# Transformer layer with attention, gated recurrence, 32 routed experts and gated embedding

A Trainium2 kernel in Tile, and a series of changes to it. Each change is traced through the code, then its result is given.

The kernel normalises 256 tokens, projects them with weights split into a high and a low F32R part, runs attention and a gated recurrence, and adds the output projection to `h`. A router then gives each of 32 experts up to 64 token slots; tokens are gathered by one-hot matmuls, pass `gate_up`, `hidden` and `down`, and are scattered with their gates into the PSUM tiles `acc`. Weight chunks are listed in `seq` in the order of use; `fill` loads them on the sync queue into slots that `Slots` counts, `need` hands a chunk over, and `used` gives its slot back (`split` does so for a chunk that it splits) and loads the next. `overflow` handles experts with more than 64 tokens under a runtime condition, and a sigmoid gate on the embedding projection `pp` ends the layer. Tile orders readers and writers with semaphores and assigns the slots.

## The inputs

The reference program's inputs, by name, type and shape:

~~~text
x: float32 [1, 256, 1024]
p: float32 [1, 1, 256, 256]
positions: int32 [1, 256]
mix_norm_g: float32 [1, 1024]
w_in: float32 [1, 1024, 3584]
q_norm_g: float32 [1, 64]
k_norm_g: float32 [1, 64]
hgrn_lb_logits: float32 [2, 512]
hgrn_norm_g: float32 [1, 128]
w_out: float32 [1, 1024, 1024]
ffn_norm_g: float32 [1, 1024]
router_w: float32 [1, 1024, 32]
router_b: float32 [1, 32]
expert_w_gate_up: float32 [1, 32, 1024, 2048]
expert_b_gate_up: float32 [1, 32, 2048]
expert_w_down: float32 [1, 32, 1024, 1024]
expert_b_down: float32 [1, 32, 1024]
ple_proj: float32 [1, 256, 1024]
ple_gate: float32 [1, 1024, 1024]
~~~

## The kernel

This version passes the check below. Parts that the changes do not touch are left out, as marked.

~~~python
import math
from collections import deque
from contextlib import ExitStack
import numpy as np
import concourse.bass as bass
import concourse.tile as tile
from concourse import mybir
from concourse._compat import with_exitstack
F32 = mybir.dt.float32
F32R = mybir.dt.float32r
BF = mybir.dt.bfloat16
I32 = mybir.dt.int32
U32 = mybir.dt.uint32
AF = mybir.ActivationFunctionType
OP = mybir.AluOpType
X = mybir.AxisListType.X
D = 1024
T = 256
E = 32
EPS = 1e-6
SLOTS = 64
NEG = -1.0e30
Z_ORDER = ["ka", "fh", "qa", "qh", "va", "ih", "gh"]
STEPS = [[1, 1, 0, 1, 0, 0, 0, 0, 0, 1], [1, 0, 1], [0, 1], [0, 0, 1, 0], [], [], [1, 0, 1, 1, 1, 0], [0], [1, 0, 1,
         0, 0, 1], [0, 0], [0, 1, 1, 0, 0, 1], [1, 0, 1, 1, 0, 0], [0, 1, 0, 1, 1, 0, 0, 1], [0, 0, 1, 1, 0, 1, 1, 0,
         0, 0, 1, 1, 1, 1, 0, 0, 0, 0, 1, 0, 0, 1, 1]]
GATE = [(0, 0), (1, 0), (0, 1), (1, 1)]
POOL_FIRST = [1, 3, 4, 5, 8, 9, 12, 14, 16, 17, 18, 20, 23, 25, 28, 30]
N_SLOTS, N_HIGHS, N_MORE = 19, 12, 2
E_PLE, E_SPILL = 20, 22
def constants():
    P = np.arange(128)
    ident = np.eye(128, dtype=np.float32)
    t = np.arange(256)
    dl = t[:, None] - t[None, :]
    c = ((dl >= 0) & (dl <= 128)).astype(np.float32)
    for dil in (4, 16):
        c += ((dl >= 0) & (dl % dil == 0)).astype(np.float32)
    logc = np.where(c > 0, np.log(np.maximum(c, 1.0)), NEG).astype(np.float32)
    am = np.concatenate([logc[:128, :128], logc[128:]], axis=1)
    hm = []
    for L in (64, 32, 16, 8, 4, 2, 1):
        s, q = P[:, None], P[None, :]
        hm.append((s // (2 * L) == q // (2 * L)) & (s % (2 * L) < L) & (q % (2 * L) >= L))
    hm.append(P[:, None] == P[None, :])
    hm = np.concatenate([m.astype(np.float32) for m in hm], axis=1)
    tri = (P[:, None] < P[None, :]).astype(np.float32)
    half = 8
    inv = (500000.0 ** (-np.arange(half, dtype=np.float32) / np.float32(half))).astype(np.float32)
    inv = np.broadcast_to(inv, (128, 8))
    slot = np.broadcast_to(np.tile(np.arange(1, 65, dtype=np.float32), 2), (128, 128))
    sel = np.zeros((128, 32, 2), np.float32)
    for k in range(128):
        sel[k, k % 32, (k // 32) % 2] = 1.0
    sel = sel.reshape(128, 64)
    scan = np.ones((128, 1024), np.float32)
    scan[:, ::64] = 0.0
    parts = dict(ident=ident, inv=inv, am=am, hm=hm, tri=tri, slot=slot, sel=sel, scan=scan)
    at, off = {}, 0
    for n, a in parts.items():
        at[n] = (off, a.shape[1])
        off += a.shape[1]
    return at, np.ascontiguousarray(np.concatenate([np.asarray(a, np.float32) for a in parts.values()], axis=1))
class Halves:
    def __init__(self, t):
        self.t = t
    def __getitem__(self, i):
        p, j, c = i
        return self.t[j // 2][p, j % 2, c]
class Slots:
    def __init__(self, pool, n):
        self.pools, self.room, self.live = [pool], [n], [0]
    def more(self, pool, n):
        self.pools.append(pool)
        self.room.append(n)
        self.live.append(0)
    def left(self):
        return sum(self.room) - sum(self.live)
    def new(self, shape, dtype, name, raw=False):
        k = len(self.pools) - 1 if raw and self.live[-1] < self.room[-1] else 0
        if self.live[k] >= self.room[k]:
            k = len(self.pools) - 1 - k
        self.live[k] += 1
        assert self.live[k] <= self.room[k], (name, self.live)
        t = self.pools[k].tile(shape, dtype, name=name, tag="s")
        return (t, k) if raw else t
    def free(self, k=1, pool=0):
        self.live[pool] -= k
@with_exitstack
def layer(ctx, tc, A, at):
    nc = tc.nc
    pe, act, dve, pool, sp = nc.tensor, nc.scalar, nc.vector, nc.gpsimd, nc.sync
    pers = ctx.enter_context(tc.tile_pool(name="pers", bufs=1))
    S = Slots(ctx.enter_context(tc.tile_pool(name="slots", bufs=N_SLOTS)), N_SLOTS)
    w_in = A["w_in"][0].rearrange("(j p) n -> p j n", p=128)
    w_out = A["w_out"][0].rearrange("(j p) n -> p j n", p=128)
    p_gate = A["ple_gate"][0].rearrange("(j p) n -> p j n", p=128)
    seq, src = [], {}
    def add(name, hf, w, c=0):
        seq.append((name, hf))
        src[name, hf] = w[:, 4 * hf:4 * hf + 4, c:c + 512]
    Z = {"qa": 0, "ka": 512, "va": 1024, "qh": 1536, "fh": 2048, "ih": 2560, "gh": 3072}
    for n in Z_ORDER:
        for hf in range(2):
            add(n, hf, w_in, Z[n])
    for hf in range(2):
        for n in range(2):
            add(("wo", n), hf, w_out, 512 * n)
    w_gu = A["expert_w_gate_up"][0].rearrange("e (j p) n -> e j p n", p=128)
    w_dn = A["expert_w_down"][0].rearrange("e (j k p) n -> e j p k n", p=128, k=2)
    def expert(kind, e):
        w, n = (w_gu, 8) if kind == "GU" else (w_dn, 4)
        for j in range(n):
            seq.append(((kind, e), j))
            src[(kind, e), j] = w[e, j]
    for e in range(E):
        expert("GU", e)
        if e and e < E - 1:
            expert("D", e - 1)
        if e == E_PLE:
            seq.append(("pj", 0))
            src["pj", 0] = A["ple_proj"][0].rearrange("(j p) n -> p j n", p=128)
    expert("D", E - 2)
    expert("D", E - 1)
    for n, hf in GATE:
        add(("pg", n), hf, p_gate, 512 * n)
    place = {k: i for i, k in enumerate(seq)}
    st = {"next": 0, "raw": 0, "cap": 0, "split": 0, "keep": 0}
    raw, parts, owner = {}, {}, {}
    def fill():
        while st["raw"] < st["cap"] and st["next"] < len(seq) and S.left() > st["keep"]:
            k = seq[st["next"]]
            st["next"] += 1
            st["raw"] += 1
            if k[0][0] == "GU":
                shape = [128, 2048]
            elif k[0][0] == "D" or k[0] == "pj":
                shape = [128, 2, 1024]
            else:
                shape = [128, 4, 512]
            t, at_ = S.new(shape, F32, "raw", True)
            sp.dma_start(t, src[k])
            raw[k] = t, at_
    def cap(n, keep=0):
        st["cap"], st["keep"] = n, keep
        fill()
    def native(k):
        return k[0] == "pj" or k[0][0] in ("GU", "D", "pg")
    def split(k):
        w, at_ = raw.pop(k)
        if native(k):
            parts[k] = (w, at_)
            return
        i = place[k]
        his, los = [], []
        for o in (0, 2):
            hi, lo = (hip.tile([128, 2, 512], F32R, name=a, tag="h") for a in ("hi", "lo"))
            his.append(hi)
            los.append(lo)
            act.activation(hi, w[:, o:o + 2], AF.Copy)
            (pool if i in POOL_FIRST else dve).tensor_tensor(lo, w[:, o:o + 2], hi.bitcast(F32), OP.subtract)
        S.free(1, at_)
        parts[k] = (Halves(his), Halves(los))
    def ahead(name, hf, n):
        i = place[name, hf]
        while st["split"] < min(i + 1 + n, len(seq)):
            split(seq[st["split"]])
            st["split"] += 1
    def need(name, hf):
        ahead(name, hf, 0)
        r = parts.pop((name, hf))
        if native((name, hf)):
            owner[name, hf] = r[1]
        return r
    def used(name, hf, n=1):
        if native((name, hf)):
            S.free(1, owner.pop((name, hf)))
        st["raw"] -= 1
        ahead(name, hf, n)
        fill()
    h = S.new([128, 2, D], F32, "h")
    def const(name, t=None, p=pers, q=sp):
        o, n = at[name]
        if t is None:
            t = p.tile([128, n], F32, name="c_" + name)
        q.dma_start(t, A["consts"][:, o:o + n])
        return t
    for tt in range(2):
        sp.dma_start(h[:, tt, :], A["x"][0, tt * 128:(tt + 1) * 128, :])
    ident = const("ident")
    rows = pers.tile([24, 128], F32, name="rows")
    sp.dma_start(rows[0:8], A["mix_norm_g"].rearrange("o (j p) -> (o j) p", p=128))
    sp.dma_start(rows[8:16], A["ffn_norm_g"].rearrange("o (j p) -> (o j) p", p=128))
    sp.dma_start(rows[16:24], A["hgrn_lb_logits"].rearrange("l (j p) -> (l j) p", p=128))
    gcol = pers.tile([128, 24], F32, name="gcol")
    def lnexp():
        act.preload_act_table_set("natural_log_exp_and_others")
    def rsqrt(y, v, tag):
        n = v.shape[1]
        a = pers.tile([128, n], F32, name="rs_a" + tag)
        b = pers.tile([128, n], F32, name="rs_b" + tag)
        dve.tensor_scalar(a.bitcast(I32), v.bitcast(I32), 1, None, op0=OP.arith_shift_right)
        dve.tensor_scalar(b.bitcast(I32), a.bitcast(I32), -1.0, float(0x5F3759DF), op0=OP.mult, op1=OP.add)
        for k in range(3):
            dve.scalar_tensor_tensor(a, v, -0.5, b, op0=OP.mult, op1=OP.mult)
            dve.tensor_tensor(a, a, b, OP.mult)
            dve.scalar_tensor_tensor(y if k == 2 else b, a, 1.5, b, op0=OP.add, op1=OP.mult)
    def row_rstd(tag):
        ss = pers.tile([128, 2], F32, name="ss" + tag)
        junk = S.new([128, 2, D], F32, "junk")
        for tt in range(2):
            act.activation(junk[:, tt, :], h[:, tt, :], AF.Square, accum_out=ss[:, tt:tt + 1])
        S.free()
        vv = pers.tile([128, 2], F32, name="vv" + tag)
        dve.tensor_scalar(vv, ss, 1.0 / D, EPS, op0=OP.mult, op1=OP.add)
        r = pers.tile([128, 2], F32, name="rstd" + tag)
        rsqrt(r, vv, tag)
        return r
    mx = ExitStack()
    mp = mx.enter_context(tc.tile_pool(name="mix", bufs=1, side="right"))
    hx = ExitStack()
    hip = hx.enter_context(tc.tile_pool(name="highs", bufs=N_HIGHS, side="right"))
    ps = ctx.enter_context(tc.tile_pool(name="psum", bufs=1, space=bass.MemoryType.PSUM))
    def bank():
        return ps.tile([128, 512], F32, name="bk", bufs=4)
    mm = misc = bank
    def pz():
        return ps.tile([128, 1024], F32, name="pz", bufs=2)
# ... lines 229 to 234 left out
    def carve(n):
        o = mt_at[0]
        mt_at[0] += n
        assert mt_at[0] <= 2048
        return mt[:, o:o + n]
# ... lines 240 to 244 left out
    qg = carve(128).rearrange("p (a d) -> p a d", a=2)
    sp.dma_start(qg[:, 0, :], A["q_norm_g"][0:1, :].to_broadcast([128, 64]))
    sp.dma_start(qg[:, 1, :], A["k_norm_g"][0:1, :].to_broadcast([128, 64]))
    hng = carve(128)
    sp.dma_start(hng, A["hgrn_norm_g"][0:1, :].to_broadcast([128, 128]))
    dve.tensor_scalar(hng, hng, 0.5, None, op0=OP.mult)
    pos_i = mp.tile([128, 2], I32, name="pos_i")
    sp.dma_start(pos_i, A["positions"].rearrange("o (t p) -> p (o t)", p=128))
    rw = mp.tile([128, 8, E], F32, name="rw")
    pool.dma_start(rw, A["router_w"][0].rearrange("(j p) e -> p j e", p=128))
    rb = mp.tile([128, E], F32, name="rb")
    pool.dma_start(rb, A["router_b"][0:1, :].to_broadcast([128, E]))
    tri = const("tri", q=pool, p=mp)
    slot = const("slot", q=pool)
    sel2 = const("sel", q=pool)
    p0 = bank()
    pe.transpose(p0[:, :24], rows, ident[:24, :24])
    act.activation(gcol, p0[:, :24], AF.Copy)
    dg = carve(256).rearrange("p (a d) -> p a d", a=2)
    for tt in range(2):
        dve.tensor_scalar(dg[:, tt, :], ident, rstd[:, tt:tt + 1], None, op0=OP.mult)
    for j in range(0, 8, 2):
        b = bank()
        for jj in range(2):
            for tt in range(2):
                pe.matmul(b[:, jj * 256 + tt * 128:jj * 256 + tt * 128 + 128], h[:, tt, (j + jj) * 128:(j + jj) * 128 + 128],
                          dg[:, tt, :], start=True, stop=True)
        for jj in range(2):
            s = b[:, jj * 256:jj * 256 + 256]
            g = gcol[:, j + jj:j + jj + 1]
            act.activation(ahi[:, j + jj, :], s, AF.Copy, scale=g)
            dve.scalar_tensor_tensor(alo[:, j + jj, :], s, g, ahi[:, j + jj, :].bitcast(F32), op0=OP.mult, op1=OP.subtract)
    streams = [deque(), deque()]
    steps = iter(STEPS)
    def step(q):
        while q:
            try:
                next(q[0])
                return
            except StopIteration:
                q.popleft()
    def pump():
        for k in next(steps, ()):
            step(streams[k])
    def drain(*which):
        while any(streams[k] for k in which):
            for k in which:
                step(streams[k])
    def ready(zs):
        for todo, q in ((todo_a, streams[0]), (todo_h, streams[1])):
            while todo and (todo[0][0] is None or todo[0][0] in zs):
                n, f = todo.pop(0)
                q.append(f() if n is None else f(zs[n]))
    def zchunk(name, t, fm):
        for hf in range(2):
            hi, lo = need(name, hf)
            if fm:
                for hh in range(4):
                    o = t[:, hh * 256:hh * 256 + 256]
                    f = slice(hh * 128, hh * 128 + 128)
                    for jj in range(4):
                        j = 4 * hf + jj
                        first = hf == 0 and jj == 0 and hh % 2 == 0
                        last = hf == 1 and jj == 3 and hh % 2 == 1
                        pe.matmul(o, hi[:, jj, f], ahi[:, j, :], start=first, stop=False, skip_group_check=True)
                        pe.matmul(o, hi[:, jj, f], alo[:, j, :], start=False, stop=False, skip_group_check=True)
                        pe.matmul(o, lo[:, jj, f], ahi[:, j, :], start=False, stop=last, skip_group_check=True)
            else:
                for tt in range(2):
                    o = t[:, tt * 512:tt * 512 + 512]
                    s = slice(tt * 128, tt * 128 + 128)
                    for jj in range(4):
                        j = 4 * hf + jj
                        pe.matmul(o, ahi[:, j, s], hi[:, jj, :], start=j == 0, stop=False)
                        pe.matmul(o, ahi[:, j, s], lo[:, jj, :], start=False, stop=False)
                        pe.matmul(o, alo[:, j, s], hi[:, jj, :], start=False, stop=j == 7)
            used(name, hf)
            if hf:
                zs[name] = t
                ready(zs)
            pump()
    cs = mp.tile([128, 2, 2, 8], F32, name="cs")
    def rope_tables():
        pf = mp.tile([128, 2], F32, name="pf")
        dve.tensor_copy(pf, pos_i)
        ang = mp.tile([128, 2, 8], F32, name="ang")
        for tt in range(2):
            dve.tensor_scalar(ang[:, tt, :], inv, pf[:, tt:tt + 1], None, op0=OP.mult)
        n = mp.tile([128, 2, 8], F32, name="n")
        big = 12582912.0
        dve.tensor_scalar(n, ang, 1.0 / (2 * math.pi), big, op0=OP.mult, op1=OP.add)
        dve.tensor_scalar(n, n, big, None, op0=OP.subtract)
        c1, c2 = 6.28125, 0.0019350051879882812
        for c in (c1, c2, 2 * math.pi - c1 - c2):
# ... lines 339 to 341 left out
        hs = mp.tile([128, 2, 8], F32, name="hs")
# ... lines 343 to 347 left out
    lb = mp.tile([128, 2, 4], F32, name="lb")
    def lower_bound():
        l0, l1 = gcol[:, 16:20], gcol[:, 20:24]
        m = mp.tile([128, 4], F32, name="lbm")
        dve.tensor_tensor(m, l0, l1, OP.max)
        e = mp.tile([128, 2, 4], F32, name="lbe")
        dve.tensor_tensor(e[:, 0, :], l0, m, OP.subtract)
        dve.tensor_tensor(e[:, 1, :], l1, m, OP.subtract)
        act.activation(e, e, AF.Exp)
        dve.tensor_tensor(m, e[:, 0, :], e[:, 1, :], OP.add)
        dve.reciprocal(m, m)
        dve.tensor_tensor(lb[:, 0, :], e[:, 0, :], m, OP.mult)
        dve.tensor_scalar(lb[:, 1, :], lb[:, 0, :], -1.0, 1.0, op0=OP.mult, op1=OP.add)
    lower_bound()
    B = {}
# ... lines 363 to 379 left out
    def hgrn_q(p):
        sg = B["W"][0]
        act.activation(sg, p, AF.Tanh, scale=0.5)
        yield
        dve.scalar_tensor_tensor(B["hq"], sg, 1.0, p, op0=OP.add, op1=OP.mult)
        yield
    def hgrn_levels():
# ... lines 387 to 393 left out
        W = B["W"][0]
        W4 = v4(W)
        ends = mp.tile([128, 4], F32, name="ends")
# ... lines 397 to 418 left out
        def scale(L, W):
            v5 = lambda t: t.rearrange("p (n two l) -> p n two l", two=2, l=L)
            Wv, Kv, Qv, Fv = v5(W), v5(hk), v5(hq), v5(hf_)
            if L == 1:
                dve.tensor_copy(Wv[:, :, 0, :], Kv[:, :, 0, :])
                dve.tensor_tensor(Wv[:, :, 1, :], Qv[:, :, 1, :], Fv[:, :, 1, :], OP.mult)
            else:
                dve.tensor_tensor(Wv[:, :, 0, :], Wv[:, :, 0, :], Kv[:, :, 0, :], OP.mult)
                dve.tensor_tensor(Wv[:, :, 1, :], Wv[:, :, 1, :], Qv[:, :, 1, :], OP.mult)
# ... lines 428 to 436 left out
        for li, L in enumerate(levels):
            W = B["W"][(li + 1) % 2]
# ... lines 439 to 458 left out
    def hgrn_gate(p):
        G2 = S.new([128, 2, 1024], F32, "G2")
        B.update(gt=G2[:, 0], oo=G2[:, 1])
        act.activation(B["gt"], p, AF.Tanh, scale=0.5)
        yield
        dve.scalar_tensor_tensor(B["gt"], B["gt"], 1.0, p, op0=OP.add, op1=OP.mult)
        g4 = B["gt"].rearrange("p (a v) -> p a v", v=128)
        dve.tensor_tensor(g4, g4, hng[:, None, :].to_broadcast([128, 8, 128]), OP.mult)
        yield
    def hgrn_out():
# ... lines 469 to 481 left out
        s8 = mp.tile([128, 8], F32, name="os8")
# ... lines 483 to 485 left out
        v8 = mp.tile([128, 8], F32, name="ov8")
        r8 = mp.tile([128, 8], F32, name="or8")
# ... lines 488 to 508 left out
    def put_cat(j, n, b):
        o = B["chi"][:, j:j + n, :].rearrange("p j t -> p (j t)")
        act.activation(o, b[:, :n * 256], AF.Copy)
        dve.tensor_tensor(B["clo"][:, j:j + n, :].rearrange("p j t -> p (j t)"), b[:, :n * 256], o.bitcast(F32), OP.subtract)
    def qk_norm(p, gi, dst, scale):
# ... lines 514 to 517 left out
        s16 = mp.tile([128, 16], F32, name="s16")
        dve.tensor_reduce(s16, sq.rearrange("p (a d) -> p a d", d=64), X, OP.add)
        v16 = mp.tile([128, 16], F32, name="v16")
        dve.tensor_scalar(v16, s16, 1.0 / 64, EPS, op0=OP.mult, op1=OP.add)
        r16 = mp.tile([128, 16], F32, name="r16")
# ... lines 523 to 553 left out
    def attention():
        V = B["V"]
# ... lines 556 to 558 left out
        mx_ = mp.tile([128, 16], F32, name="amx")
        den = mp.tile([128, 16], F32, name="aden")
        rden = mp.tile([128, 16], F32, name="arden")
# ... lines 562 to 607 left out
    def values_read():
        B["vr"] = B.get("vr", 0) + 1
        if B["vr"] == 2:
            S.free()
    def cat():
        if "chi" not in B:
            B["chi"] = S.new([128, 8, T], F32R, "chi")
            B["clo"] = S.new([128, 8, T], F32R, "clo")
    def evac(o, p):
        act.activation(o, p, AF.Copy)
        yield
    def lazy(n):
        if n not in B:
            a, b_ = ("QT", "KT") if n in ("QT", "KT") else ("V", "vh")
            t = S.new([128, 2, 1024], F32, a)
            B.update({a: t[:, 0], b_: t[:, 1]})
        return B[n]
    def q_norm(p):
        yield from qk_norm(p, 0, lazy("QT"), 0.125)
    def k_norm(p):
        yield from qk_norm(p, 1, lazy("KT"), 1.0)
    def evac(n):
        def f(p):
            act.activation(lazy(n), p, AF.Copy)
            yield
        return f
# ... lines 634 to 644 left out
    ones = mp.tile([128, 128], F32, name="ones")
# ... lines 646 to 648 left out
    def wo(hf, n, look=1):
        hi, lo = need(("wo", n), hf)
        for tt in range(2):
            o = po[n][:, tt * 512:tt * 512 + 512]
            s = slice(tt * 128, tt * 128 + 128)
            for jj in range(4):
                j = 4 * hf + jj
                pe.matmul(o, B["chi"][:, j, s], hi[:, jj, :], start=j == 0, stop=False)
                pe.matmul(o, B["chi"][:, j, s], lo[:, jj, :], start=False, stop=False)
                pe.matmul(o, B["clo"][:, j, s], hi[:, jj, :], start=False, stop=j == 7)
        used(("wo", n), hf, look)
    wo(0, 0)
    pump()
# ... lines 662 to 668 left out
    def small(*shape):
        n = int(np.prod(shape))
        t = tms[:, tm_at[0]:tm_at[0] + n]
        tm_at[0] += n
        return t.rearrange("p (a b) -> p a b", b=shape[-1]) if len(shape) > 1 else t
    braw = S.new([128, 2, D], F32, "braw")[:, 0, :]
    hT = S.new([128, 8, T], F32, "hT")
# ... lines 676 to 679 left out
    ss4 = pers.tile([128, 2, 2], F32, name="ss4")
    bl = None
    def add_h(n):
        for tt in range(2):
            hs_ = h[:, tt, n * 512:n * 512 + 512]
            dve.tensor_tensor(hs_, hs_, po[n][:, tt * 512:tt * 512 + 512], OP.add)
            act.activation(tms[:, 1024 + 512 * tt:1536 + 512 * tt], hs_, AF.Square, accum_out=ss4[:, n, tt:tt + 1])
    def logits(n):
        nonlocal bl
        for j in (4 * n, 4 * n + 2):
# ... lines 690 to 694 left out
            if j % 4:
                act.activation(o, b, AF.Copy)
            else:
                dve.tensor_copy(o, b)
        if not n:
            bl = bank()
        for j in range(4 * n, 4 * n + 4):
            for tt in range(2):
                pe.matmul(bl[:, tt * 32:tt * 32 + 32], hT[:, j, tt * 128:tt * 128 + 128], rw[:, j, :], start=j == 0 and tt == 0, stop=j == 7,
                          skip_group_check=True)
    wo(1, 0)
    add_h(0)
# ... lines 707 to 710 left out
    vv2 = pers.tile([128, 2], F32, name="vv2")
    rstd2 = pers.tile([128, 2], F32, name="rstd2")
# ... lines 713 to 718 left out
    wp = ctx.enter_context(tc.tile_pool(name="work", bufs=1))
    R = {e: {} for e in range(E)}
    bgu = wp.tile([128, D], F32R, name="bgu")
    halves = (slice(0, 64), slice(64, 128))
    def onehot(e):
        s = wp.tile([128, 2, 64], F32, name="sx", bufs=2)
        for tt in range(2):
            dve.tensor_scalar(s[:, tt, :], slot[:, 0:64], posx[:, tt, e:e + 1], rstd2[:, tt:tt + 1], op0=OP.is_equal, op1=OP.mult)
        R[e]["S"] = s
        b = wp.tile([128, 2, 64], F32R, name="sb", bufs=2)
        pool.tensor_copy(b, sel2[:, 2 * e:2 * e + 2, None].to_broadcast([128, 2, 64]))
        R[e]["sel"] = b.rearrange("p n s -> p (n s)")
    def gather_rows(e):
        s = R[e]["S"]
        b = bank()
        for tt in range(2):
            for n in range(2):
                pe.matmul(b[halves[n], :], s[:, tt, :], h[:, tt, n * 512:n * 512 + 512], start=tt == 0, stop=tt == 1, skip_group_check=True)
        r = wp.tile([128, 512], F32, name="xr", bufs=2)
        act.activation(r, b, AF.Copy)
        R[e]["r"] = r
    def gather_columns(e):
        r = R[e]["r"]
        b = bank()
        for c in range(4):
            pe.transpose(b[:, c * 128:c * 128 + 128], r[:, c * 128:c * 128 + 128], ident)
        x = wp.tile([128, 4, 2, 64], F32, name="x", bufs=2)
        for n in range(2):
            g = gcol[:, 8 + 4 * n:12 + 4 * n, None].to_broadcast([128, 4, 64])
            dve.tensor_tensor(x[:, :, n, :], b.rearrange("p (c n s) -> p c n s", c=4, n=2)[:, :, n, :], g, OP.mult)
        R[e]["x"] = x
# ... lines 750 to 752 left out
    mr = small(2, 40)
    sel = small(2, E)
    nmx = small(2)
    ex = small(2, E)
    sm = small(2)
    gates = pers.tile([128, 2, E], F32, name="gates")
    posx = pers.tile([128, 2, E], F32, name="posx")
    dve.memset(lg[:, :, 32:40], NEG)
    dve.memset(rep[:, :, 4:8], NEG)
    for tt in range(2):
# ... lines 763 to 765 left out
        dve.match_replace(mr[:, tt, :], rep[:, tt, :], lg[:, tt, :], 3.0e38)
    dve.tensor_scalar(sel, mr[:, :, 0:32], 1.0e38, None, op0=OP.is_ge)
    bp = bank()
    pe.matmul(bp[:, 0:32], tri, sel[:, 0, :], start=True, stop=True)
    pe.matmul(bp[:, 32:64], ones, sel[:, 0, :], start=True, stop=False)
    pe.matmul(bp[:, 32:64], tri, sel[:, 1, :], start=False, stop=True)
    dve.scalar_tensor_tensor(posx, bp[:, 0:64].rearrange("p (t e) -> p t e", t=2), 1.0, sel, op0=OP.add, op1=OP.mult)
    onehot(0)
    gather_rows(0)
    gather_columns(0)
    pe.matmul(bp[:, 64:96], ones, sel[:, 0, :], start=True, stop=False)
    pe.matmul(bp[:, 64:96], ones, sel[:, 1, :], start=False, stop=True)
    dve.tensor_scalar(nmx, mx8[:, :, 0], -1.0, None, op0=OP.mult)
    for tt in range(2):
        act.activation(ex[:, tt, :], lg[:, tt, 0:32], AF.Exp, bias=nmx[:, tt:tt + 1])
        dve.scalar_tensor_tensor(gates[:, tt, :], ex[:, tt, :], 1.0, sel[:, tt, :], op0=OP.mult, op1=OP.mult, accum_out=sm[:, tt:tt + 1])
    dve.reciprocal(sm, sm)
    for tt in range(2):
        dve.tensor_scalar(gates[:, tt, :], gates[:, tt, :], sm[:, tt:tt + 1], None, op0=OP.mult)
    most = pers.tile([128, 1], F32, name="most")
    most_i = pers.tile([128, 1], I32, name="most_i")
    gover = pers.tile([128, 2, E], F32, name="gover")
    def spill():
        dve.tensor_reduce(most, bp[:, 64:96], X, OP.max)
        dve.tensor_copy(most_i, most)
        dve.tensor_scalar(gover, posx, float(SLOTS), None, op0=OP.is_gt)
        dve.tensor_tensor(gover, gover, gates, OP.mult)
    act.activation(bgu, braw, AF.Copy)
    for r in (slice(64, 96), slice(96, 128)):
        pool.tensor_tensor(bgu[r, :], braw[r, :], bgu[r, :].bitcast(F32), OP.subtract)
    spill()
    S.free(3)
    mx.close()
    S.more(ctx.enter_context(tc.tile_pool(name="more", bufs=N_MORE, side="right")), N_MORE)
    pT = pt = None
    def late_loads():
        nonlocal pt
        pt = S.new([128, 2, D], F32, "pt")
        for tt in range(2):
            pool.dma_start(pt[:, 0, tt * 256:tt * 256 + 256], A["p"][0, 0, tt * 128:tt * 128 + 128, :])
        pool.dma_start(pt[0:32, 1, :], A["expert_b_down"][0])
    def late():
        nonlocal pT
        pT = wp.tile([128, 2, T], F32, name="pT")
        b = misc()
        for j in range(2):
            for tt in range(2):
                pe.transpose(b[:, j * 256 + tt * 128:j * 256 + tt * 128 + 128], pt[:, 0, tt * 256 + j * 128:tt * 256 + j * 128 + 128], ident)
        act.activation(pT.rearrange("p j t -> p (j t)"), b, AF.Copy)
        b = misc()
        for tt in range(2):
            pe.transpose(b[0:32, tt * 128:tt * 128 + 128], gates[:, tt, :], ident)
        gT = pt[0:32, 0, 512:768]
        act.activation(gT, b[0:32, 0:256], AF.Copy)
        for tt in range(2):
            for n in range(2):
                pe.matmul(acc[tt][n], gT[:, tt * 128:tt * 128 + 128], pt[0:32, 1, n * 512:n * 512 + 512], start=False, stop=False, skip_group_check=True)
        S.free()
    def overflow():
        flag = nc.values_load(most_i[0:1, 0:1], min_val=0, max_val=T, skip_runtime_bounds_check_because="a count of the 256 tokens")
        with tc.If(flag > SLOTS):
# ... lines 827 to 829 left out
            with tc.For_i(0, E, 1) as e:
                wgu = A["expert_w_gate_up"][0, bass.ds(e, 1)].rearrange("o k n -> (o k) n")
                wdn = A["expert_w_down"][0, bass.ds(e, 1)].rearrange("o k n -> (o k) n")
                bgu_ = A["expert_b_gate_up"][0, bass.ds(e, 1)]
                xT, gc, dgr = o2[:, 3, 0:128], o2[:, 3, 128:129], o2[:, 3, 256:384]
                for tt in range(2):
                    dve.tensor_scalar(dgr, ident, rstd2[:, tt:tt + 1], None, op0=OP.mult)
                    dve.tensor_copy(gc, gover[:, tt, bass.ds(e, 1)])
                    for n in range(2):
                        pgu = [mm(), mm()]
                        for k in range(2):
                            c = slice(k * D + n * 512, k * D + n * 512 + 512)
                            sp.dma_start(o1[:, 2 + k, :], bgu_[:, c].to_broadcast([128, 512]))
                        for j in range(8):
                            b = misc()
                            pe.matmul(b[:, 0:128], h[:, tt, j * 128:j * 128 + 128], dgr, start=True, stop=True)
                            dve.tensor_scalar(xT, b[:, 0:128], gcol[:, 8 + j:9 + j], None, op0=OP.mult)
                            for k in range(2):
                                c = slice(k * D + n * 512, k * D + n * 512 + 512)
                                sp.dma_start(o1[:, k, :], wgu[j * 128:j * 128 + 128, c])
                                pe.matmul(pgu[k], xT, o1[:, k, :], start=j == 0, stop=j == 7)
                        g, u, s_ = o2[:, 0, :], o2[:, 1, :], o2[:, 2, :]
# ... lines 852 to 862 left out
                    for n in range(2):
                        py = mm()
                        for f in range(8):
                            sp.dma_start(o1[:, 0, :], wdn[f * 128:f * 128 + 128, n * 512:n * 512 + 512])
                            pe.matmul(py, hT2[:, f, :], o1[:, 0, :], start=f == 0, stop=f == 7)
                        dve.tensor_scalar(o2[:, 2, :], py, gc, None, op0=OP.mult)
                        pe.matmul(acc[tt][n], ident, o2[:, 2, :], start=False, stop=False, skip_group_check=True)
            S.free(3)
    def prep(e):
        s = wp.tile([128, 2, 128], F32, name="sg", bufs=2)
        for tt in range(2):
            dve.tensor_scalar(s[:, tt, :], slot, posx[:, tt, e:e + 1], gates[:, tt, e:e + 1], op0=OP.is_equal, op1=OP.mult)
        b = misc()
        for tt in range(2):
            pe.transpose(b[:, tt * 128:tt * 128 + 128], s[:, tt, :], ident)
        t = wp.tile([128, 256], F32, name="st", bufs=3)
        act.activation(t, b[:, 0:256], AF.Copy)
        R[e]["ST"] = t
    def gate_up(e, between):
        G, U = mm(), mm()
        x = R[e]["x"]
        for k, P in enumerate((G, U)):
            pe.matmul(P, R[e]["sel"], bgu[:, k * 512:k * 512 + 512], start=True, stop=False,
                      skip_group_check=True)
        for j in range(8):
            w, _ = need(("GU", e), j)
            for k, P in enumerate((G, U)):
                for n in range(2):
                    c = k * D + n * 512
                    pe.matmul(P[halves[n], :], x[:, j % 4, j // 4, :], w[:, c:c + 512], start=False, stop=j == 7, skip_group_check=True)
            used(("GU", e), j, 0)
            for f in between.get(j, ()):
                f()
        gm = wp.tile([128, 512], F32, name="gm")
        sg = wp.tile([128, 512], F32, name="sgm")
        um = wp.tile([128, 512], F32, name="um")
        dve.tensor_scalar(gm, G, 7.0, None, op0=OP.min)
        act.activation(sg, gm, AF.Sigmoid, scale=1.702)
        dve.tensor_scalar(um, U, 7.0, -7.0, op0=OP.min, op1=OP.max)
        dve.scalar_tensor_tensor(um, um, 1.0, gm, op0=OP.add, op1=OP.mult)
        dve.tensor_tensor(um, um, sg, OP.mult)
        R[e]["u"] = um
    def hidden(e):
        u = R[e]["u"]
        b = misc()
        for c in range(4):
            pe.transpose(b[:, c * 128:c * 128 + 128], u[:, c * 128:c * 128 + 128], ident)
        t = wp.tile([128, 4, 2, 64], F32, name="ht", bufs=2)
        act.activation(t.rearrange("p c n s -> p (c n s)"), b, AF.Copy)
        R[e]["h"] = t
    def down(e):
        P = mm()
        t = R[e]["h"]
        for j in range(4):
            w, _ = need(("D", e), j)
            for k in range(2):
                f = 2 * j + k
                for n in range(2):
                    pe.matmul(P[halves[n], :], t[:, f % 4, f // 4, :], w[:, k, n * 512:n * 512 + 512], start=f == 0, stop=f == 7,
                              skip_group_check=True)
            used(("D", e), j, 0)
        y = wp.tile([128, 512], F32, name="y", bufs=2)
        act.activation(y, P, AF.Copy)
        R[e]["y"] = y
    def scatter(e):
        t, y = R[e]["ST"], R[e]["y"]
        for tt in range(2):
            for n in range(2):
                pe.matmul(acc[tt][n], t[halves[n], tt * 128:tt * 128 + 128], y[halves[n], :], start=e == 0, stop=False, skip_group_check=True)
    acc2 = [pz(), pz()]
    acc = [[acc2[n][:, tt * 512:tt * 512 + 512] for n in range(2)] for tt in range(2)]
    def project():
        pw, _ = need("pj", 0)
        t = S.new([128, 2, D], F32, "pp")
        for tt in range(2):
            for n in range(2):
                b = misc()
                for j in range(2):
                    pe.matmul(b, pT[:, j, tt * 128:tt * 128 + 128], pw[:, j, n * 512:n * 512 + 512], start=j == 0, stop=j == 1)
                act.activation(t[:, tt, n * 512:n * 512 + 512], b, AF.Copy)
        used("pj", 0, 0)
        return t
    for e in range(E):
        todo = {j: [] for j in range(8)}
        if e > 1:
            todo[0].append(lambda: scatter(e - 2))
        todo[1].append(lambda: prep(e))
        if e + 1 < E:
            todo[2].append(lambda: onehot(e + 1))
            todo[3].append(lambda: gather_rows(e + 1))
            todo[5].append(lambda: gather_columns(e + 1))
        gate_up(e, todo)
        if e:
            down(e - 1)
        hidden(e)
        if e == E_PLE - 2:
            st["keep"] += 2
        if e == E_PLE - 1:
            late_loads()
        if e == E_PLE:
            late()
            st["keep"] -= 2
            pp = project()
        if e == E_SPILL - 1:
            st["keep"] += 3
        if e == E_SPILL:
            overflow()
            st["keep"] -= 3
            fill()
    scatter(E - 2)
    down(E - 1)
    scatter(E - 1)
    fhi = S.new([128, 8, T], F32R, "fhi")
    flo = S.new([128, 8, T], F32R, "flo")
    sgs = S.new([128, 4, 512], F32, "sgs")
    def final(n):
        c = slice(n * 512, n * 512 + 512)
        for tt in range(2):
            dve.tensor_tensor(h[:, tt, c], h[:, tt, c], acc[tt][n], OP.add)
        for j in (4 * n, 4 * n + 2):
            b = misc()
            for k in range(2):
                for tt in range(2):
                    pe.transpose(b[:, k * 256 + tt * 128:k * 256 + tt * 128 + 128], h[:, tt, (j + k) * 128:(j + k) * 128 + 128], ident)
            o = fhi[:, j:j + 2, :].rearrange("p j t -> p (j t)")
            act.activation(o, b, AF.Copy)
            dve.tensor_tensor(flo[:, j:j + 2, :].rearrange("p j t -> p (j t)"), b, o.bitcast(F32), OP.subtract)
    pg = {}
    def gate_split(n, hf):
        w, _ = need(("pg", n), hf)
        hi = S.new([128, 4, 512], F32R, "ghi")
        lo = S.new([128, 4, 512], F32R, "glo")
        for o in (0, 2):
            act.activation(hi[:, o:o + 2], w[:, o:o + 2], AF.Copy)
            dve.tensor_tensor(lo[:, o:o + 2], w[:, o:o + 2], hi[:, o:o + 2].bitcast(F32), OP.subtract)
        used(("pg", n), hf, 0)
        pg[n, hf] = hi, lo
    zp = {}
    def gate(n, hf):
        if not hf:
            if n:
                zp[n] = [mm(), mm()]
            else:
                t = pz()
                zp[n] = [t[:, 0:512], t[:, 512:1024]]
        p = zp[n]
        hi, lo = pg[n, hf]
        for tt in range(2):
            s = slice(tt * 128, tt * 128 + 128)
            for jj in range(4):
                j = 4 * hf + jj
                pe.matmul(p[tt], fhi[:, j, s], hi[:, jj, :], start=j == 0, stop=False)
                pe.matmul(p[tt], fhi[:, j, s], lo[:, jj, :], start=False, stop=False)
                pe.matmul(p[tt], flo[:, j, s], hi[:, jj, :], start=False, stop=j == 7)
            if hf:
                for c0 in range(0, 512, 256):
                    c = slice(n * 512 + c0, n * 512 + c0 + 256)
                    sg = sgs[:, 2 * n + tt, c0:c0 + 256]
                    act.activation(sg, p[tt][:, c0:c0 + 256], AF.Sigmoid)
                    dve.tensor_tensor(sg, sg, pp[:, tt, c], OP.mult)
                    dve.tensor_tensor(sg, sg, h[:, tt, c], OP.add)
                    sp.dma_start(A["out"][0, tt * 128:tt * 128 + 128, c], sg)
    final(0)
    gate_split(*GATE[0])
    final(1)
    for k in GATE[1:]:
        gate_split(*k)
    for k in GATE:
        gate(*k)
_INS = ["x", "p", "positions", "mix_norm_g", "w_in", "q_norm_g", "k_norm_g", "hgrn_lb_logits", "hgrn_norm_g", "w_out",
        "ffn_norm_g", "router_w", "router_b", "expert_w_gate_up", "expert_b_gate_up", "expert_w_down", "expert_b_down",
        "ple_proj", "ple_gate"]
def kernel(**inputs):
    import concourse.bacc as bacc
    from concourse.bass_utils import run_bass_kernel_spmd
    at, consts = constants()
    nc = bacc.Bacc("TRN2", target_bir_lowering=False, num_devices=1)
    arrays, A = {}, {}
    for name in [*_INS, "consts"]:
        a = consts if name == "consts" else np.ascontiguousarray(inputs[name])
        arrays["in_" + name] = a
        A[name] = nc.dram_tensor("in_" + name, a.shape, mybir.dt.from_np(a.dtype), kind="ExternalInput").ap()
    A["out"] = nc.dram_tensor("out_0", (1, T, D), F32, kind="ExternalOutput").ap()
    with tile.TileContext(nc, schedule_with_timeline_sim=True) as tc:
        layer(tc, A, at)
    r = run_bass_kernel_spmd(nc, [arrays], core_ids=[0])
    return r.results[0]["out_0"]
~~~

## The check

Each version is built for the chip and then run in the instruction-level simulator with its race detector on. The run must end, and the outputs must be finite and agree with the reference within bounds. A version can fail by a data race (a PSUM bank conflict among them), a semaphore race, a deadlock, NaN or inf, wrong values, a read of memory that it has not written, or a refusal by the build. The simulator fills memory that was never written with NaN and refuses most reads of bytes that still belong to an earlier tile. Tile gives a tile its slot at its first write; tiles of one tag take their slots in the order in which the code first writes them, while other ready work may be reordered; a deadlock over slots is found when the kernel is built.

## Change 1, to the kernel above

~~~diff
--- before.py
+++ after.py
@@ -26,7 +26,7 @@
          0, 0, 1, 1, 1, 1, 0, 0, 0, 0, 1, 0, 0, 1, 1]]
 GATE = [(0, 0), (1, 0), (0, 1), (1, 1)]
 POOL_FIRST = [1, 3, 4, 5, 8, 9, 12, 14, 16, 17, 18, 20, 23, 25, 28, 30]
-N_SLOTS, N_HIGHS, N_MORE = 19, 12, 2
+N_SLOTS, N_HIGHS, N_MORE = 19, 12, 1
 E_PLE, E_SPILL = 20, 22
 def constants():
     P = np.arange(128)
~~~

The change lowers `N_MORE` from 2 to 1, so the pool `more` that joins `S` after `mx.close()` holds one slot instead of two. Two things are to be checked: whether `S.new` places `pt` and the tiles of `overflow` in the pool from which `S.free` counts them off, and whether the live tiles from `fhi` to the last `glo` fit the remaining slots.

`S.new` puts a tile that is not raw in pool 0 unless `self.live[0]` has reached 19, and `S.free(1)` or `S.free(3)` without a pool credits pool 0. A raw chunk takes the one slot of `more` whenever it is open, so every load by `fill` leaves that pool full. After `st["keep"] += 2`, `gate_up(19)` and `down(18)` make 12 `used` calls; `fill` holds back two slots and the last call loads a chunk. Every open slot then lies in pool 0, and `pt` goes there. The next 12 calls end in the same state, `late` frees `pt`, and `pp` follows it into pool 0. After `st["keep"] += 3`, 12 more calls leave at least three open slots in pool 0 for the three tiles that `S.free(3)` in `overflow` takes off.

After `scatter(E - 1)`, `h`, `pp` and four gate chunks are in use: six tiles. `fhi`, `flo` and `sgs` make nine. Each `gate_split` adds `ghi` and `glo` before `used` frees its chunk, so the fourth reaches 9 + 8 - 3 = 14. Pool 0 alone has 19 slots, so the assert in `S.new` holds.

Verdict: it passes the check.

Result: the version passed the check.

## Change 2, to the kernel above

This one passes the check and is taken as given; a later change starts from it.

~~~diff
--- before.py
+++ after.py
@@ -121,9 +121,9 @@
             seq.append(("pj", 0))
             src["pj", 0] = A["ple_proj"][0].rearrange("(j p) n -> p j n", p=128)
     expert("D", E - 2)
-    expert("D", E - 1)
     for n, hf in GATE:
         add(("pg", n), hf, p_gate, 512 * n)
+    expert("D", E - 1)
     place = {k: i for i, k in enumerate(seq)}
     st = {"next": 0, "raw": 0, "cap": 0, "split": 0, "keep": 0}
     raw, parts, owner = {}, {}, {}
@@ -970,11 +970,23 @@
             st["keep"] -= 3
             fill()
     scatter(E - 2)
-    down(E - 1)
-    scatter(E - 1)
-    fhi = S.new([128, 8, T], F32R, "fhi")
-    flo = S.new([128, 8, T], F32R, "flo")
+    fT = S.new([128, 8, T], F32, "fT")
     sgs = S.new([128, 4, 512], F32, "sgs")
+    def last_down(n):
+        P = mm()
+        t = R[E - 1]["h"]
+        for c in range(4):
+            for k in range(2):
+                f = 4 * k + c
+                if (f // 2) not in last:
+                    last[f // 2], _ = need(("D", E - 1), f // 2)
+                w = last[f // 2]
+                pe.matmul(P[halves[k], :], t[:, c, k, :], w[:, f % 2, n * 512:n * 512 + 512], start=c == 0, stop=c == 3, skip_group_check=True)
+        y = wp.tile([128, 512], F32, name="y", bufs=2)
+        act.activation(y, P, AF.Copy)
+        for tt in range(2):
+            pe.matmul(acc[tt][n], R[E - 1]["ST"][:, tt * 128:tt * 128 + 128], y, start=False, stop=True, skip_group_check=True)
+    last = {}
     def final(n):
         c = slice(n * 512, n * 512 + 512)
         for tt in range(2):
@@ -984,19 +996,7 @@
             for k in range(2):
                 for tt in range(2):
                     pe.transpose(b[:, k * 256 + tt * 128:k * 256 + tt * 128 + 128], h[:, tt, (j + k) * 128:(j + k) * 128 + 128], ident)
-            o = fhi[:, j:j + 2, :].rearrange("p j t -> p (j t)")
-            act.activation(o, b, AF.Copy)
-            dve.tensor_tensor(flo[:, j:j + 2, :].rearrange("p j t -> p (j t)"), b, o.bitcast(F32), OP.subtract)
-    pg = {}
-    def gate_split(n, hf):
-        w, _ = need(("pg", n), hf)
-        hi = S.new([128, 4, 512], F32R, "ghi")
-        lo = S.new([128, 4, 512], F32R, "glo")
-        for o in (0, 2):
-            act.activation(hi[:, o:o + 2], w[:, o:o + 2], AF.Copy)
-            dve.tensor_tensor(lo[:, o:o + 2], w[:, o:o + 2], hi[:, o:o + 2].bitcast(F32), OP.subtract)
-        used(("pg", n), hf, 0)
-        pg[n, hf] = hi, lo
+            act.activation(fT[:, j:j + 2, :].rearrange("p j t -> p (j t)"), b, AF.Copy)
     zp = {}
     def gate(n, hf):
         if not hf:
@@ -1006,14 +1006,12 @@
                 t = pz()
                 zp[n] = [t[:, 0:512], t[:, 512:1024]]
         p = zp[n]
-        hi, lo = pg[n, hf]
+        w, _ = need(("pg", n), hf)
         for tt in range(2):
             s = slice(tt * 128, tt * 128 + 128)
             for jj in range(4):
                 j = 4 * hf + jj
-                pe.matmul(p[tt], fhi[:, j, s], hi[:, jj, :], start=j == 0, stop=False)
-                pe.matmul(p[tt], fhi[:, j, s], lo[:, jj, :], start=False, stop=False)
-                pe.matmul(p[tt], flo[:, j, s], hi[:, jj, :], start=False, stop=j == 7)
+                pe.matmul(p[tt], fT[:, j, s], w[:, jj, :], start=j == 0, stop=j == 7)
             if hf:
                 for c0 in range(0, 512, 256):
                     c = slice(n * 512 + c0, n * 512 + c0 + 256)
@@ -1022,13 +1020,12 @@
                     dve.tensor_tensor(sg, sg, pp[:, tt, c], OP.mult)
                     dve.tensor_tensor(sg, sg, h[:, tt, c], OP.add)
                     sp.dma_start(A["out"][0, tt * 128:tt * 128 + 128, c], sg)
+    last_down(0)
+    last_down(1)
     final(0)
-    gate_split(*GATE[0])
     final(1)
-    for k in GATE[1:]:
-        gate_split(*k)
-    for k in GATE:
-        gate(*k)
+    for n, hf in GATE:
+        gate(n, hf)
 _INS = ["x", "p", "positions", "mix_norm_g", "w_in", "q_norm_g", "k_norm_g", "hgrn_lb_logits", "hgrn_norm_g", "w_out",
         "ffn_norm_g", "router_w", "router_b", "expert_w_gate_up", "expert_b_gate_up", "expert_w_down", "expert_b_down",
         "ple_proj", "ple_gate"]
~~~

## Change 3, to the kernel above

~~~diff
--- before.py
+++ after.py
@@ -107,7 +107,7 @@
         for n in range(2):
             add(("wo", n), hf, w_out, 512 * n)
     w_gu = A["expert_w_gate_up"][0].rearrange("e (j p) n -> e j p n", p=128)
-    w_dn = A["expert_w_down"][0].rearrange("e (j k p) n -> e j p k n", p=128, k=2)
+    w_dn = A["expert_w_down"][0].rearrange("e (j p k) n -> e j p k n", p=128, k=2)
     def expert(kind, e):
         w, n = (w_gu, 8) if kind == "GU" else (w_dn, 4)
         for j in range(n):
@@ -139,7 +139,11 @@
             else:
                 shape = [128, 4, 512]
             t, at_ = S.new(shape, F32, "raw", True)
-            sp.dma_start(t, src[k])
+            if place[k]:
+                sp.dma_start(t, src[k])
+            else:
+                for o in (0, 2):
+                    sp.dma_start(t[:, o:o + 2], src[k][:, o:o + 2])
             raw[k] = t, at_
     def cap(n, keep=0):
         st["cap"], st["keep"] = n, keep
~~~

The change reorders the `w_dn` view from `(j k p)` to `(j p k)` and loads the first entry of `seq` with two DMAs instead of one. Two things are to be checked: whether the row in partition `p` of `w[:, k, :]` in `down` matches the hidden unit in partition `p` of `t[:, f % 4, f // 4, :]`, and whether both DMAs together fill the tile before `split` reads it.

In `gate_up`, row half `halves[n]` of `um` holds hidden units `n * 512` to `n * 512 + 511`. `hidden` transposes them in blocks of 128, so partition `p` of `t[:, f % 4, f // 4, :]` is hidden unit 128f + p. With `f = 2 * j + k` that is 256j + 128k + p. The new view `"e (j p k) n -> e j p k n"` puts row 256j + 2p + k of the down weights in partition `p` of `w[:, k, :]`. The two agree only where p = 127k, which is 2 of the 256 rows of a chunk. For j = 0, k = 0, partition 1 multiplies hidden unit 1 by weight row 2.

The shape stays `[128, 2, 1024]`, so the chunk still loads and the matmul in `down` sums mismatched products over the partitions. This happens in all 32 experts; `scatter` carries each `y` into `acc`, and `final` adds it to `h`.

`place[k]` is 0 only for `("ka", 0)`. Its two DMAs write blocks 0 to 1 and 2 to 3 of a `[128, 4, 512]` tile, all of it, and Tile makes the readers in `split` wait for both. This place holds; the output is wrong through `w_dn`.

Verdict: it gives wrong values.

Result: the version gave wrong values.

~~~text
output 0 (1, 256, 1024): relative error 4.582e-01 (under 2e-2 is asked for); farthest at (0, 132, 723): 0.3684810996055603 for 3.8499584197998047
~~~

## Change 4, on top of change 2

~~~diff
--- before.py
+++ after.py
@@ -26,7 +26,7 @@
          0, 0, 1, 1, 1, 1, 0, 0, 0, 0, 1, 0, 0, 1, 1]]
 GATE = [(0, 0), (1, 0), (0, 1), (1, 1)]
 POOL_FIRST = [1, 3, 4, 5, 8, 9, 12, 14, 16, 17, 18, 20, 23, 25, 28, 30]
-N_SLOTS, N_HIGHS, N_MORE = 19, 12, 2
+N_SLOTS, N_HIGHS, N_MORE = 19, 12, 1
 E_PLE, E_SPILL = 20, 22
 def constants():
     P = np.arange(128)
@@ -121,9 +121,9 @@
             seq.append(("pj", 0))
             src["pj", 0] = A["ple_proj"][0].rearrange("(j p) n -> p j n", p=128)
     expert("D", E - 2)
+    expert("D", E - 1)
     for n, hf in GATE:
         add(("pg", n), hf, p_gate, 512 * n)
-    expert("D", E - 1)
     place = {k: i for i, k in enumerate(seq)}
     st = {"next": 0, "raw": 0, "cap": 0, "split": 0, "keep": 0}
     raw, parts, owner = {}, {}, {}
~~~

The change lowers `N_MORE` to 1 and moves the last expert's down weights back ahead of the gate weights in `seq`. Two things are to be checked: whether `S.new` places `pt` and the tiles of `overflow` in the pool that `S.free` later credits, and whether `fill` has loaded the last eight chunks by the time `last_down` and `gate` call `need`, with no `used` between.

`pt`, `pp` and the tiles of `overflow` are not raw, so `S.new` takes pool 0 while `self.live[0]` is under 19, and the `S.free` calls for `pt` and the tiles of `overflow` credit pool 0. The one slot of `more` is offered to raw chunks first, so any load by `fill` closes it. Between each raise of `st["keep"]` and the first allocation it serves, and again before `pp`, stand 12 `used` calls, eight of `gate_up` and four of `down`, the last of which loads a chunk. The two or three slots held back are therefore open in pool 0, where the tiles go and where those that are freed are taken off.

Behind `("D", E - 2)` stand eight entries: four down chunks, then four gate chunks. The version it starts from has the same eight there and also calls no `used` after `down(E - 2)`, so `st["cap"]`, untouched here, admits eight. Of 20 slots `h` and `pp` hold two, so the last `fill` reaches the end of `seq`.

`last_down` asks for chunks 0, 2, 1, 3. `ahead` moves 1 into `parts` while reaching 2, and `gate` then follows `GATE`, the order of `seq`. With `fT` and `sgs`, 12 tiles are live.

Verdict: it passes the check.

Result: the version passed the check.
